# A change to a kernel

A Trainium2 kernel in raw Bass. Each change is traced through the code before it is run; then its result is given, and at the end why.

## The inputs

From the reference program:

~~~python
D_MODEL = 1024
BATCH = 1
SEQ = 256
DEPTH = 2
D_FF = 2816
CONV_K = 4
SSM_EXPAND = 2
SSM_INNER = SSM_EXPAND * D_MODEL
SSM_HEAD_DIM = 64
SSM_HEADS = SSM_INNER // SSM_HEAD_DIM
SSM_GROUPS = 4
SSM_STATE = 128
SSM_CONV_DIM = SSM_INNER + 2 * SSM_GROUPS * SSM_STATE
SSM_CHUNK = 128
DN_HEADS = 8
DN_HEAD_K = 128
DN_HEAD_V = 128
DN_K_DIM = DN_HEADS * DN_HEAD_K
DN_V_DIM = DN_HEADS * DN_HEAD_V
DN_CONV_DIM = 2 * DN_K_DIM + DN_V_DIM
DN_CHUNK = 64
IN_SPLIT_SIZES = (SSM_INNER, SSM_CONV_DIM, SSM_HEADS,
                  DN_CONV_DIM, DN_V_DIM, DN_HEADS, DN_HEADS,
                  D_MODEL, D_MODEL)
IN_DIM = sum(IN_SPLIT_SIZES)
EPS = 1e-6
HEAD_DIM = 64
N_HEADS_MOBA = 6
N_HEADS_MLA = 4
N_HEADS_FOX = 6
MOBA_BLOCK = 256
MOBA_TOPK = 3
MOBA_Q_BLOCK = 32
Q_BLOCK = 128
MLA_Q_RANK = 256
MLA_KV_RANK = 128
MLA_NOPE_DIM = 64
MLA_ROPE_DIM = 32
MLA_V_DIM = 64
MLA_QK_DIM = MLA_NOPE_DIM + MLA_ROPE_DIM
ROPE_THETA = 10000.0
T5_BUCKETS = 32
T5_MAX_DIST = 1024
def setup_inputs(seed=0):
    out = dict(first_inputs(seed))
    for name, value in second_inputs(seed + 1).items():
        if name != "x":
            out[name + "_2"] = value
    return out
def setup_inputs(seed=0):
    import zlib
    import numpy as np
    out = dict(_drawn_inputs(seed))
    spreads = {}
    factors = {'dn_norm': 4.252, 'ffn2_norm': 3.655, 'conv_b_2': 4.938, 'ssm_norm': 3.075}
    for name, (base, spread) in spreads.items():
        noise = np.random.default_rng([zlib.crc32(name.encode()), seed]).standard_normal(out[name].shape)
        drawn = base * np.exp(spread * noise) if base else spread * noise
        out[name] = __import__('jax').numpy.asarray(drawn.astype(out[name].dtype))
    for name, factor in factors.items():
        out[name] = (out[name] * factor).astype(out[name].dtype)
    return out
~~~

## The kernel

This version passes the check below. Parts that the changes do not touch are left out, as marked.

~~~python
from contextlib import ExitStack
from dataclasses import dataclass
import numpy as np
import concourse.bass as bass
from concourse import mybir
F32 = mybir.dt.float32
F32R = mybir.dt.float32r
ALU = mybir.AluOpType
FN = mybir.ActivationFunctionType
AX_X = mybir.AxisListType.X
P = 128
S = 256
# ... lines 13 to 19 left out
SI, SG, SH, SP, SN = 2048, 4, 32, 64, 128
HG = SH // SG
SCONV = SI + 2 * SG * SN
DH, DK = 8, 128
# ... lines 24 to 33 left out
AH, MH, XH_, HD = 6, 4, 6, 64
QR, KVR, ROPE = 256, 128, 32
QKD = 96
# ... lines 37 to 50 left out
PAR2, NPAR2 = table([("mix_pre", ND), ("mix_post", ND), ("ffn_pre", ND), ("ffn_post", ND), ("b_f", 1),
                     ("q_norm", QR // P), ("kv_norm", 1), ("cw", KC2 * 2 * NF), ("cb", 2 * NF)])
# ... lines 53 to 63 left out
        self.sem = k.ctx.enter_context(k.nc.semaphore(name))
        self.place = {step: i + 1 for i, step in enumerate(steps)}
        self.told = 0
    def on(self, rnd, step):
        return rnd * len(self.place) + self.place[step]
    def one(self, rnd, step):
        self.told += 1
        assert self.told == self.on(rnd, step), (self.sem, rnd, step, self.told)
        return 1
# ... lines 73 to 108 left out
def wide(mask, n, width=P):
    return mask.unsqueeze(1).to_broadcast([P, n, width])
# ... lines 111 to 117 left out
DELTA_PE = ("turned", "kk", "qk", "ut", "mp1", "mt1", "mu1", "mp2", "mt2", "mu2", "mp3", "mt3",
# ... lines 119 to 125 left out
class Memory:
    def __init__(self, nc):
        self.nc, self.at = nc, 2048
    def put(self, name, shape, dt=F32, past=0):
        n = 4
        for s in shape[1:]:
            n *= s
        unit = 1024 if n >= 1024 else 64
        self.at = -(-(self.at - past) // unit) * unit + past
        t = self.nc.alloc_sbuf_tensor_at(name, shape, dt, offset=self.at)
        self.at += -(-n // 32) * 32
        assert self.at <= 228160, (name, self.at)
        return t
class Kernel:
    def __init__(self, nc, ctx, io):
        self.nc, self.ctx, self.io, self.layer = nc, ctx, io, 0
        self.psum = ctx.enter_context(nc.psum_tensor("psum", [P, 8, 512], F32))
        sem = lambda name: ctx.enter_context(nc.semaphore(name))
# ... lines 144 to 154 left out
        self.rows_act, self.rows_dve = line("rows_act", ("eg", "dec")), line("rows_dve", ("gaps", "clamped"))
        self.bias_line_out, self.bias_in, self.stored = sem("bias_line_out"), sem("bias_in"), sem("out_stored")
        self.io_pe = line("turned_pe", ("x0", "x1", "x2", "x3", "out0", "out1"))
        self.io_dve = line("turned_dve", ("h0", "h1", "h2", "h3", "out0", "out1"))
        self.norm_act, self.norm_dve = line("norm_act", NORM_ACT), line("norm_dve", NORM_DVE)
        self.norm_pe = line("norm_pe", ("summed",))
        self.added = line("added", ("b0", "b1", "b2", "b3"))
        self.ffn_act, self.ffn_dve = line("ffn_act", ("gate", "hi")), line("ffn_dve", ("gs", "us", "mult", "lo"))
        self.conv_act, self.silu_act = line("conv_act", ("tap0", "tap1")), line("silu_act", ("out",))
        self.conv_dve = line("conv_dve", ("pad", "a0", "b0", "a1", "b1", "a2", "b2"))
        self.cgate_act, self.cup_act = line("cgate_act", ("tap0", "tap1")), line("cup_act", ("tap0", "tap1"))
        self.cgate_dve = line("cgate_dve", ("pad", "a0", "b0", "a1", "b1"))
        self.cup_dve = line("cup_dve", ("pad", "a0", "b0", "a1", "b1"))
        self.small_act = line("small_act", ("abs", "exp", "ln", "nega", "negd", "te", "beta", "abs2", "exp2", "ln2", "eg"))
        self.small_dve = line("small_dve", ("raw_a", "raw", "dt", "sp", "la", "ac", "g", "sp2", "scd", "gc", "bg",
                                            "cols"))
        self.small_pe = line("small_pe", ("turned",))
        self.unit_act, self.unit_dve = line("unit_act", ("out",)), line("unit_dve", ("out",))
# ... lines 173 to 180 stand in the diff
                                            "both2", "lo2", "d3", "both3", "lo3"))
        self.merge_act = line("merge_act", ("hi0", "hi1", "hi2", "hi3"))
        self.bias_pe, self.bias_dve = line("bias_pe", ("line", "flip")), line("bias_dve", ("copy", "neg"))
        self.bias_act = line("bias_act", ("t5",))
        self.qn_act, self.qn_dve = line("qn_act", ("sq", "ln", "rs", "hi")), line("qn_dve", ("scaled", "lo"))
        self.kn_act, self.kn_dve = line("kn_act", ("sq", "ln", "rs", "hi")), line("kn_dve", ("scaled", "lo"))
        self.lat_pe = line("latent_pe", ("q_sum", "kv_sum", "rot", "va", "vf"))
        self.lat_act = line("latent_act", ("abs", "exp", "ln", "km", "vm", "qm"))
        self.lat_dve = line("latent_dve", ("fg", "f", "logf", "scan", "cum", "neg", "rq", "qcos", "ksin", "kcos",
                                           "qrot", "krot", "va", "vf"))
        self.att = [tuple(line(f"attend{side}_{e}", steps) for e, steps in (
            ("pe", ("scores", "turned", "out")), ("act", ("p0", "p1", "p2", "p3", "pt")),
# ... lines 193 to 195 left out
        self.fin_act, self.fin_dve = line("final_act", ("sq0", "sq1", "sq2", "sq3")), line(
            "final_dve", ("h0", "h1", "h2", "h3"))
# ... lines 198 to 205 left out
    def bank(self, i):
        return self.psum[:, i, :]
# ... lines 208 to 211 left out
    def rs(self, n=2):
        return self.scale[:, 0, :].unsqueeze(1).to_broadcast([P, n, S])
def layout(k):
    m = Memory(k.nc)
    k.h, k.tmp = m.put("h", [P, ND, S]), m.put("tmp", [P, ND, S])
    k.xh, k.xl = m.put("x_hi", [P, ND, S], F32R, 192), m.put("x_lo", [P, ND, S], F32R, 192)
    k.scale, k.ones = m.put("rs", [P, 2, S]), m.put("ones", [P, P])
    k.eps, k.con0, k.one_row = m.put("eps", [P, 2]), m.put("con0", [P, NCON0]), m.put("one_row", [XH_, S])
    k.pv, k.pv2 = m.put("pv", [P, L, NPAR1]), m.put("pv2", [P, L, NPAR2])
    k.gb, k.ub = m.put("gate", [P, 2, 2 * S]), m.put("up", [P, 2, 2 * S])
    k.raw = [m.put(f"raw{i}", [P, BLK]) for i in range(RING)]
    k.hi = [m.put(f"w_hi{i}", [P, BLK], F32R) for i in range(RING)]
    k.lo = [m.put(f"w_lo{i}", [P, BLK], F32R) for i in range(RING)]
    k.con1 = m.put("con1", [P, NCON1])
    k.act, k.up = k.gb[:, 0, :], k.ub[:, 0, :]
    base = m.at
    k.hid_h, k.hid_l = m.put("hid_hi", [P, NF, S], F32R, 192), m.put("hid_lo", [P, NF, S], F32R, 192)
    late = m.at
    m.at = base
    k.nega = m.put("nega", [P, 2])
    k.cols, k.pad = m.put("cols", [P, 6 * SH + 8 * DH]), m.put("pad", [P, 2, 3 + S])
    yd = m.at
    k.yd_h, k.yd_l = m.put("yd_hi", [P, DH, S], F32R, 224), m.put("yd_lo", [P, DH, S], F32R, 224)
    after_yd, m.at = m.at, yd
    k.qk = m.put("qk_scales", [P, 2 * DH, S], F32, 224)
    at = m.at = max(m.at, after_yd)
    k.qkv = m.put("qkv", [P, 3 * DH, S], F32, 192)
    work = m.at
    k.xbc = k.qkv
    m.at = at
    k.ys_h = m.put("ys_hi", [P, SI // P, S], F32R, 192)
    m.at = work
    k.zd = m.put("zd", [P, DH, S])
    k.dn = {n: m.put("dn_" + n, [P, c]) for n, c in (("un", 1024), ("qd", 1024), ("kbg", 1024), ("kdec", 1024),
                                                    ("vb", 1024), ("kk", 512), ("aqk", 512), ("km", 512),
                                                    ("eg", DH * S), ("dec", DH * P), ("beta", DH * P))}
    last = m.at
    m.at = work
    k.sm = {n: m.put("ssm_" + n, [P, c]) for n, c in (("w", 2048), ("cs", 1024), ("cb", 512), ("bt", 2 * P),
                                                      ("xd", 1024), ("xe", 512))}
    k.sm["state"] = k.act
    k.spread = [m.put(f"ssm_spread{i}", [P, HG * S]) for i in range(2)]
    k.gates = m.put("gates", [P, 2 * ND, S])
    last = m.at = max(m.at, last)
    k.hs, k.hd = m.put("heads_ssm", [SH, 5, S]), m.put("heads_dn", [DH, 6, S])
    m.at = last
    k.z = m.put("z", [P, SI // P, S], F32, 192)
    m.at = last
    k.ys_l = m.put("ys_lo", [P, SI // P, S], F32R, 192)
    m.at = work
    k.mg_h, k.mg_l = m.put("merged_hi", [P, ND, S], F32R, 160), m.put("merged_lo", [P, ND, S], F32R, 160)
    m.at = late
    k.con2, k.t5 = m.put("con2", [P, NCON2]), m.put("t5_bias", [P, AH, S + P])
    after = m.at
    k.cont, k.relb = m.put("con_t5", [P, NCONT]), m.put("rel_bias", [32, AH])
    k.line_, k.slid = m.put("bias_line", [AH, S + P]), m.put("bias_slid", [P, AH, S])
    m.at = base
    k.qm, k.km, k.kr = m.put("q_mla", [P, MH, S]), m.put("k_mla", [P, MH, S]), m.put("k_rope", [P, 2, S])
    k.va, k.vf, k.vm = m.put("v_moba", [P, 2, 3 * P]), m.put("v_fox", [P, 2, 3 * P]), m.put("v_mla", [P, 2, S])
    k.abuf = [[m.put(f"{n}{i}", shape) for n, shape in (("scores", [P, 2, S + P]), ("probs_t", [P, 2, S + P]),
                                                       ("softmax", [P, 3, 4]))] for i in range(2)]
    k.dec = m.put("decay", [XH_, 4, S])
    k.lat_h, k.lat_l = m.put("latent_hi", [P, 3, S], F32R), m.put("latent_lo", [P, 3, S], F32R)
    assert m.at <= late
    m.at = after
    k.pa, k.pf = m.put("proj_a", [P, 12, S]), m.put("proj_f", [P, 9, S])
    m.at = after
    k.pads, k.y = m.put("pads2", [P, 4, 2 + S]), m.put("sums", [P, ND, S])
    m.at = max(m.at, after + 21 * S * 4)
    k.oin_h, k.oin_l = m.put("heads_hi", [P, ND, S], F32R, 192), m.put("heads_lo", [P, ND, S], F32R, 192)
    k.att_out = k.tmp
def chunk_parts(w, l, row, n, col, cols=None):
    w = w[l:l + 1]
    if cols is None:
# ... lines 286 to 289 left out
    return [((lambda r, a=a: r[:, :].rearrange("p (c n) -> p c n", c=4)[:, :, a * P:a * P + P]),
             whole[:, :, cols[a]:cols[a] + P].rearrange("o (c p) n -> p (o c) n", p=P)) for a in range(2)]
# ... lines 292 to 295 left out
class Plan:
    def __init__(self, k):
        self.k, self.rounds = k, {}
    def unit(self, w, l, col, nk, src, kind, arg, line, step, cols=None):
# ... lines 300 to 305 left out
        for c in range(0, nk, 4):
            n = min(4, nk - c)
            out.append(Block(chunk_parts(w, l, c * P, n, col, cols), n * 256, u, (*src, c, n), c == 0, c + n == nk))
# ... lines 309 to 328 left out
def weight_plan(k, io):
    p = Plan(k)
    x, hid, ys, yd, mg = (k.xh, k.xl), (k.hid_h, k.hid_l), (k.ys_h, k.ys_l), (k.yd_h, k.yd_l), (k.mg_h, k.mg_l)
    def adds(name, w, l, nk, src, nxt, scale):
        p.run(name, [p.unit(w, l, 256 * n, nk, src, "add", (n, nxt, scale), k.added, f"b{n}") for n in range(4)])
# ... lines 334 to 351 left out
    for l in range(L):
        ffn("ffn1", l, ("mix_norm", l))
        w = io["w_in"]
        p.run(f"mix_a{l}", [p.unit(w, l, None, ND, x, "small", (l,), k.small_dve, "raw", (COL_DT, COL_B))]
# ... lines 356 to 424 left out
def act_split(k, w):
    nc, b = k.nc, w.split
    w.split += 1
    if b < len(k.blocks):
# ... lines 429 to 432 left out
        nc.scalar.copy(k.hi[b % RING][:, 0:n], k.raw[b % RING][:, 0:n]).then_inc(k.hi_made, 1)
def lo_split(k, w, eng, by):
    b = w.split
    w.split += 1
    if b < len(k.blocks) and k.lo_by[b] == by:
        n = k.blocks[b].width
        eng.wait_ge(k.hi_made, b + 1)
        eng.tensor_tensor(k.lo[b % RING][:, 0:n], k.raw[b % RING][:, 0:n], k.hi[b % RING][:, 0:n].bitcast(F32),
                          ALU.subtract).then_inc(k.lo_made[by], 1)
# ... lines 442 to 497 left out
def act_stream(k, w, name, side=None):
# ... lines 499 to 504 left out
def dve_stream(k, w, name, side=None):
# ... lines 506 to 577 left out
    bank = k.bank(u.bank)
# ... lines 579 to 614 left out
        ins = nc.scalar.activation(k.xh[:, c, :], k.h[:, c, :], FN.Copy, scale=gain(c))
# ... lines 616 to 621 left out
        ins = nc.vector.scalar_tensor_tensor(k.xl[:, c, :], k.h[:, c, :], gain(c), k.xh[:, c, :].bitcast(F32),
                                             ALU.mult, ALU.subtract)
# ... lines 624 to 644 left out
def act_rsqrt(k, a, n, out, sums, width):
    nc = k.nc
    nc.scalar.activation(out, sums, FN.Ln, scale=1.0 / width, bias=k.eps[:, 0:1]).then_inc(a.sem, a.one(n, "ln"))
    nc.scalar.wait_ge(a.sem, a.on(n, "ln"))
    nc.scalar.activation(out, out, FN.Exp, scale=-0.5).then_inc(a.sem, a.one(n, "rs"))
# ... lines 650 to 663 left out
def act_add(k, w, u):
    p, nxt, scale = u.arg
# ... lines 666 to 672 left out
def dve_add(k, w, u):
    nc, (p, nxt, scale), n = k.nc, u.arg, u.rnd
    hb = flat(k.h[:, two(p), :])
    nc.vector.wait_ge(k.mm_done, u.done)
    nc.vector.scalar_tensor_tensor(hb, k.bank(u.bank), scale, hb, ALU.mult, ALU.add).then_inc(
# ... lines 678 to 692 left out
def act_hidden(k, u):
    nc, a, d, n = k.nc, k.ffn_act, k.ffn_dve, u.rnd
    i = u.arg[1]
    nc.scalar.wait_ge(d.sem, d.on(n, "mult"))
    nc.scalar.copy(flat(k.hid_h[:, two(i), :]), k.ub[:, n % 2, :]).then_inc(a.sem, a.one(n, "hi"))
# ... lines 698 to 708 left out
def dve_hidden(k, u):
# ... lines 710 to 715 left out
    nc.vector.tensor_tensor(up, up, g, ALU.mult).then_inc(d.sem, d.one(n, "mult"))
    yield
    nc.vector.wait_ge(a.sem, a.on(n, "hi"))
    nc.vector.tensor_tensor(flat(k.hid_l[:, two(i), :]), up, flat(k.hid_h[:, two(i), :]).bitcast(F32),
                            ALU.subtract).then_inc(d.sem, d.one(n, "lo"))
# ... lines 721 to 724 left out
def taps_act(k, a, n, d, taps, weight, bias, pad, acc):
    nc = k.nc
    nc.scalar.wait_ge(d.sem, d.on(n, "pad"))
    for j in range(2):
        nc.scalar.activation(acc[:, j, :], pad[:, j, taps - 1:taps - 1 + S], FN.Identity, scale=weight(j, taps - 1),
                             bias=bias(j) if bias else 0.0).then_inc(a.sem, a.one(n, f"tap{j}"))
def pad_dve(k, d, u, n, taps, pad, before):
# ... lines 732 to 735 left out
    nc.vector.tensor_tensor(pad[:, :, taps - 1:taps - 1 + S], pair(k.bank(u.bank)), k.rs(), ALU.mult).then_inc(
        d.sem, d.one(n, "pad"))
# ... lines 738 to 753 left out
def act_conv(k, w, u):
    nc, n, (c, dst), l = k.nc, u.rnd, u.arg, k.layer
    weight = lambda j, t: k.pv[:, l, PAR1[u.kind][0] + 4 * (c + j) + t:PAR1[u.kind][0] + 4 * (c + j) + t + 1]
    bias = lambda j: k.pv[:, l, PAR1["ssm_cb"][0] + c + j:PAR1["ssm_cb"][0] + c + j + 1]
# ... lines 758 to 768 left out
def dve_conv(k, w, u):
# ... lines 770 to 775 left out
    pad_dve(k, k.conv_dve, u, n, 4, k.pad, 1)
    yield
    taps_dve(k, k.conv_act, k.conv_dve, n, 4, weight, k.pad, pair(k.bank(u.bank)))
# ... lines 779 to 816 left out
def small_views(k):
    raw = flat(k.tmp[0:SH, :, :])
    dt, la, ac, te, sc = (k.hs[:, i, :] for i in range(5))
    beta, g, eg, bg, ed, scd = (k.hd[:, i, :] for i in range(6))
    return (raw[:, 0:2 * S], raw[0:DH, 2 * S:3 * S], raw[0:DH, S:2 * S], dt, la, ac, te, sc, beta, g, eg, bg, ed, scd)
def act_softplus(k, n, x, scratch, line, step, names):
# ... lines 823 to 826 left out
    nc.scalar.activation(scratch, scratch, FN.Exp, scale=-1.0).then_inc(a.sem, a.one(n, names[1]))
    nc.scalar.wait_ge(a.sem, a.on(n, names[1]))
    nc.scalar.activation(scratch, scratch, FN.Ln, bias=1.0).then_inc(a.sem, a.one(n, names[2]))
def act_small(k, n):
    nc, a, d = k.nc, k.small_act, k.small_dve
    raw, raw_a, raw_b, dt, la, ac, te, sc, beta, g, eg, bg, ed, scd = small_views(k)
# ... lines 833 to 836 left out
    nc.scalar.activation(k.nega[0:SH, 0:1], par1(k, "ssm_alog", rows=SH), FN.Exp).then_inc(a.sem, a.one(n, "nega"))
    nc.scalar.activation(k.nega[0:DH, 1:2], par1(k, "dn_alog", rows=DH), FN.Exp).then_inc(a.sem, a.one(n, "negd"))
    yield
    nc.scalar.wait_ge(d.sem, d.on(n, "ac"))
    for t in range(2):
        ins = nc.scalar.activation(te[:, tile(t)], ac[:, tile(t)], FN.Exp, scale=-1.0,
                                   bias=ac[:, t * P + P - 1:t * P + P])
# ... lines 844 to 850 left out
    for c in range(S // DC):
        s = slice(c * DC, c * DC + DC)
        nc.scalar.activation(ed[:, s], g[:, s], FN.Exp, scale=-1.0, bias=g[:, c * DC + DC - 1:c * DC + DC])
    nc.scalar.activation(eg, g, FN.Exp).then_inc(a.sem, a.one(n, "eg"))
# ... lines 855 to 860 left out
def dve_small(k, u):
    nc, a, d, n = k.nc, k.small_act, k.small_dve, u.rnd
    raw, raw_a, raw_b, dt, la, ac, te, sc, beta, g, eg, bg, ed, scd = small_views(k)
    nc.vector.wait_ge(k.mm_done, u.done)
    nc.vector.tensor_tensor(raw_a, k.bank(7)[0:DH, 0:S], k.scale[0:DH, 0, :], ALU.mult).then_inc(
        d.sem, d.one(n, "raw_a"))
    nc.vector.tensor_tensor(pair(raw), pair(k.bank(u.bank)[0:SH, :]),
                            k.scale[0:SH, 0, :].unsqueeze(1).to_broadcast([SH, 2, S]), ALU.mult).then_inc(
# ... lines 869 to 871 left out
    nc.vector.tensor_scalar(dt, raw[:, 0:S], par1(k, "ssm_dtb", rows=SH), None, ALU.add).then_inc(
# ... lines 873 to 878 left out
    nc.vector.tensor_scalar(la, dt, k.nega[0:SH, 0:1], -1.0, ALU.mult, ALU.mult).then_inc(d.sem, d.one(n, "la"))
    nc.vector.wait_ge(d.sem, d.on(n, "la"))
    for t in range(2):
        ins = nc.vector.tensor_tensor_scan(ac[:, tile(t)], k.ones[0:SH, :], la[:, tile(t)], 0.0, ALU.mult, ALU.add)
    ins.then_inc(d.sem, d.one(n, "ac"))
# ... lines 884 to 889 left out
    nc.vector.tensor_scalar(scd, g, k.nega[0:DH, 1:2], -1.0, ALU.mult, ALU.mult).then_inc(d.sem, d.one(n, "scd"))
    nc.vector.wait_ge(d.sem, d.on(n, "scd"))
    for c in range(S // DC):
        s = slice(c * DC, c * DC + DC)
        ins = nc.vector.tensor_tensor_scan(g[:, s], k.ones[0:DH, 0:DC], scd[:, s], 0.0, ALU.mult, ALU.add)
    ins.then_inc(d.sem, d.one(n, "gc"))
    yield
    nc.vector.wait_ge(a.sem, a.on(n, "eg"))
    nc.vector.tensor_tensor(bg, beta, eg, ALU.mult).then_inc(d.sem, d.one(n, "bg"))
    for _ in range(10):
        yield
    nc.vector.wait_ge(k.small_pe.sem, k.small_pe.on(n, "turned"))
    nc.vector.tensor_copy(k.cols[:, :], k.bank(6)[:, 0:6 * SH + 8 * DH]).then_inc(d.sem, d.one(n, "cols"))
    yield
def pe_small(k, n):
    nc = k.nc
    raw, raw_a, raw_b, dt, la, ac, te, sc, beta, g, eg, bg, ed, scd = small_views(k)
    for _ in range(16):
        yield
    nc.tensor.wait_ge(k.small_dve.sem, k.small_dve.on(n, "bg"))
    out = k.bank(6)
    for i, a in enumerate((dt, ac, te)):
        for t in range(2):
            nc.tensor.transpose(out[:, (2 * i + t) * SH:(2 * i + t + 1) * SH], a[:, tile(t)], k.ident(SH))
    for i, a in enumerate((g, beta, bg, ed)):
        for t in range(2):
            at = 6 * SH + (2 * i + t) * DH
            ins = nc.tensor.transpose(out[:, at:at + DH], a[:, tile(t)], k.ident(DH))
    ins.then_inc(k.small_pe.sem, k.small_pe.one(n, "turned"))
    yield
def scol(k, what, t, h, n=1):
    at = (2 * ("dt", "ac", "te").index(what) + t) * SH + h
    return k.cols[:, at:at + n]
def dcol(k, what, t, h, n=1):
    at = 6 * SH + (2 * ("g", "beta", "bg", "ed").index(what) + t) * DH + h
    return k.cols[:, at:at + n]
# ... lines 926 to 933 left out
        ins = nc.tensor.matmul(k.bank(4 + 2 * (p % 2) + which), k.ones[:, :], flat(qk_scratch(k, which, p)), start=True,
                               stop=True)
    ins.then_inc(k.qk_pe.sem, k.qk_pe.one(4 * l + p, "out"))
def act_qk_ln(k, l, p):
    nc = k.nc
    nc.scalar.wait_ge(k.qk_pe.sem, k.qk_pe.on(4 * l + p, "out"))
    for which in range(2):
        ins = nc.scalar.activation(flat(qk_scratch(k, which, p)), k.bank(4 + 2 * (p % 2) + which), FN.Ln, scale=1.0,
                                   bias=k.eps[:, 0:1])
    ins.then_inc(k.qk_ln.sem, k.qk_ln.one(4 * l + p, "out"))
def act_qk_exp(k, l, p):
    nc = k.nc
    nc.scalar.wait_ge(k.qk_ln.sem, k.qk_ln.on(4 * l + p, "out"))
    for which in range(2):
        a = flat(qk_scratch(k, which, p))
        ins = nc.scalar.activation(a, a, FN.Exp, scale=-0.5, bias=0.0 if which else k.eps[:, 1:2])
# ... lines 950 to 955 left out
        ins = nc.vector.tensor_tensor(a, a, qk_scratch(k, which, p), ALU.mult)
# ... lines 957 to 979 left out
class Pair:
    def __init__(self, k, h0, side):
# ... lines 982 to 984 left out
        self.eg, self.sdec, self.sbeta = (part(n, h0 // 2, DH // 2) for n in ("eg", "dec", "beta"))
        self.state = k.act[:, side * S:side * S + S]
# ... lines 987 to 990 left out
        self.bank = lambda i: k.bank(4 + 2 * side + i)
        self.a, self.b = (self.bank(i)[:, 0:4 * DC] for i in range(2))
        self.q, self.k, self.v = (lambda h, n=n: k.qkv[:, n * DH + h0 + h, :] for n in range(3))
        self.two = lambda n: k.qkv[:, n * DH + h0:n * DH + h0 + 2, :]
        self.o = k.qkv[:, h0:h0 + 2, :]
# ... lines 996 to 1001 left out
def cs(h, c):
# ... lines 1003 to 1005 left out
def pe_delta(k, r, h0, side):
    nc, (pe, act, dve, pool), d = k.nc, k.delta[side], Pair(k, h0, side)
# ... lines 1008 to 1013 left out
    nc.tensor.wait_ge(k.qk_dve.sem, k.qk_dve.on(4 * (r // 2) + h0 // 2, "out"))
# ... lines 1015 to 1022 left out
    ins.then_inc(pe.sem, pe.one(r, "turned"))
# ... lines 1024 to 1058 left out
        ins = nc.tensor.matmul(d.bank(0)[half(a), tile(i)], d.U[half(a), square(i)], d.vb[half(a), tile(i)], start=True,
                               stop=True, skip_group_check=True)
# ... lines 1061 to 1093 left out
        ins = nc.tensor.matmul(d.bank(1)[:, n * S:n * S + S], k.ones[:, :], d.work[:, n, :], start=True, stop=True,
                               skip_group_check=True)
# ... lines 1096 to 1100 left out
def act_rows(k, l):
    nc, a = k.nc, k.rows_act
    nc.scalar.wait_ge(k.gates_in, 80 * (l + 1))
    nc.scalar.activation(k.dn["eg"][:, :], k.dn["eg"][:, :], FN.Exp).then_inc(a.sem, a.one(l, "eg"))
    nc.scalar.wait_ge(k.rows_dve.sem, k.rows_dve.on(l, "clamped"))
    nc.scalar.activation(k.dn["dec"][:, :], k.dn["dec"][:, :], FN.Exp).then_inc(a.sem, a.one(l, "dec"))
def dve_rows(k, l):
    nc, d, dec = k.nc, k.rows_dve, k.dn["dec"]
    by = dcol(k, "g", 0, 0, 2 * DH).rearrange("p (t h) -> p h t", t=2)
    nc.vector.wait_ge(k.gates_in, 80 * (l + 1))
    nc.vector.wait_ge(k.small_dve.sem, k.small_dve.on(l, "cols"))
    view = dec[:, :].rearrange("p (h t j) -> p h t j", h=DH, t=2)
    nc.vector.tensor_tensor(view, view, by.unsqueeze(3).to_broadcast([P, DH, 2, DC]), ALU.subtract).then_inc(
        d.sem, d.one(l, "gaps"))
    nc.vector.wait_ge(d.sem, d.on(l, "gaps"))
    nc.vector.tensor_scalar(dec[:, :], dec[:, :], 0.0, None, ALU.min).then_inc(d.sem, d.one(l, "clamped"))
def act_delta(k, r, h0, side):
# ... lines 1118 to 1121 left out
    nc.scalar.copy(d.T, d.b).then_inc(act.sem, act.one(r, "t"))
    yield
    for level in range(1, LEVELS):
# ... lines 1125 to 1127 left out
        nc.scalar.copy(d.M, d.a).then_inc(act.sem, act.one(r, f"m{level}"))
# ... lines 1129 to 1131 left out
    for a, src, step in ((1, d.a, "wt1"), (0, d.b, "wt")):
        nc.scalar.copy(four(d.wt)[:, :, half(a)], four(src)).then_inc(act.sem, act.one(r, step))
# ... lines 1134 to 1147 left out
    nc.scalar.activation(d.high, d.bank(1), FN.Ln, scale=1.0 / DK, bias=k.eps[:, 0:1]).then_inc(
# ... lines 1149 to 1151 left out
    nc.scalar.activation(d.high, d.high, FN.Exp, scale=-0.5).then_inc(act.sem, act.one(r, "oex"))
# ... lines 1153 to 1155 left out
    nc.scalar.copy(k.yd_h[:, h0:h0 + 2, :], d.work[:, 2:4, :]).then_inc(act.sem, act.one(r, "hi"))
def dve_delta(k, r, h0, side):
# ... lines 1158 to 1161 left out
    nc.vector.wait_ge(k.qk_dve.sem, k.qk_dve.on(4 * (r // 2) + h0 // 2, "out"))
    nc.vector.tensor_tensor(d.qd, flat(d.two(0)), d.eg, ALU.mult).then_inc(dve.sem, dve.one(r, "qd"))
    nc.vector.wait_ge(pe.sem, pe.on(r, "turned"))
    for out, scale, src in ((d.kbg, "bg", 0), (d.kdec, "ed", 0), (d.vb, "beta", 1)):
        by = dcol(k, scale, 0, 0, 2 * DH).rearrange("p (t h) -> p h t", t=2)[:, h0:h0 + 2, :]
        ins = nc.vector.tensor_tensor(grid(out), grid(d.bank(src)),
                                      by.unsqueeze(3).to_broadcast([P, 2, 2, P]), ALU.mult)
# ... lines 1169 to 1172 left out
    nc.vector.wait_ge(k.rows_act.sem, k.rows_act.on(r // 2, "dec"))
# ... lines 1174 to 1183 left out
    nc.vector.tensor_tensor(four(d.U), wide(con1(k, "eye", 0, DC), 4, DC), four(d.U), ALU.subtract).then_inc(
# ... lines 1185 to 1188 left out
    for level in range(1, LEVELS):
        yield
        if level < LEVELS - 1:
            nc.vector.wait_ge(pe.sem, pe.on(r, f"mt{level}"))
            nc.vector.tensor_tensor(d.T, d.T, d.a, ALU.subtract).then_inc(dve.sem, dve.one(r, f"mt{level}"))
        nc.vector.wait_ge(pe.sem, pe.on(r, f"mu{level}"))
        nc.vector.tensor_tensor(d.U, d.U, d.b, ALU.subtract).then_inc(dve.sem, dve.one(r, f"mu{level}"))
# ... lines 1196 to 1200 left out
    for c in range(S // DC):
        t, rows = c // 2, chunk_rows(c)
        if c:
            nc.vector.wait_ge(pe.sem, pe.on(r, f"ws{c}"))
            un_c = d.un[rows, :].rearrange("p (h t v) -> p h t v", h=2, t=2)[:, :, t, :]
            nc.vector.tensor_tensor(un_c, un_c, d.ws_p[rows, :].rearrange("p (h v) -> p h v", h=2),
                                    ALU.subtract).then_inc(dve.sem, dve.one(r, f"new{c}"))
# ... lines 1208 to 1226 left out
    nc.vector.tensor_tensor(d.high, d.high, flat(k.zd[:, h0:h0 + 2, :]), ALU.mult).then_inc(
# ... lines 1228 to 1230 left out
    nc.vector.tensor_tensor(k.yd_l[:, h0:h0 + 2, :], d.work[:, 2:4, :], k.yd_h[:, h0:h0 + 2, :].bitcast(F32),
                            ALU.subtract).then_inc(dve.sem, dve.one(r, "lo"))
def pool_delta(k, r, h0, side):
    nc, (pe, act, dve, pool), d = k.nc, k.delta[side], Pair(k, h0, side)
# ... lines 1235 to 1257 left out
        for one in list(sides):
# ... lines 1259 to 1264 left out
class Heads:
    def __init__(self, k, g, side):
        n = HG // 2
        self.h0, self.c0 = g * HG + side * n, 4 * g + 2 * side
        part = lambda a: a[:, side * a.shape[1] // 2:(side + 1) * a.shape[1] // 2]
        self.w, self.cs, self.cb, self.bt = part(k.sm["w"]), part(k.sm["cs"]), part(k.sm["cb"]), part(k.sm["bt"])
        self.xd, self.xe, self.state = part(k.sm["xd"]), part(k.sm["xe"]), part(k.sm["state"])
        self.bank = lambda i: k.bank(4 + 2 * side + i)
        nx = SI // P
        self.B, self.C = k.xbc[:, nx + g, :], k.xbc[:, nx + SG + g, :]
        self.cb_p, self.xt_p, self.y_p = self.bank(0), self.bank(1), self.bank(1)
        self.ac, self.ac_in = part(k.spread[g % 2]), k.rows_in[g % 2]
        self.y = k.tmp[:, 2 * side:2 * side + 2, :]
HN = HG // 2
def per_head(a):
    return a.rearrange("p (h s) -> p h s", h=HN)
def pe_ssm(k, r, g, side):
    nc, (pe, act, dve, pool), b = k.nc, k.ssm[side], Heads(k, g, side)
    if g == 0:
        nc.tensor.wait_ge(k.silu_act.sem, k.silu_act.on((r // SG + 1) * NCONV // 2 - 1, "out"))
    if r:
        nc.tensor.wait_ge(dve.sem, dve.on(r - 1, "skip"))
# ... lines 1287 to 1291 left out
    nc.tensor.transpose(b.cb_p[:, tile(2)], b.B[:, 0:P], k.ident()).then_inc(pe.sem, pe.one(r, "cb"))
# ... lines 1293 to 1296 left out
    ins.then_inc(pe.sem, pe.one(r, "turned"))
    yield
    yield
    nc.tensor.wait_ge(dve.sem, dve.on(r, "xe"))
    nc.tensor.wait_ge(act.sem, act.on(r, "ea"))
    nc.tensor.matmul(b.bank(0)[:, 0:S], b.bt, b.xe, start=True, stop=True).then_inc(pe.sem, pe.one(r, "state"))
    yield
    nc.tensor.wait_ge(dve.sem, dve.on(r, "w"))
    nc.tensor.wait_ge(pool.sem, pool.on(r, "cs"))
    nc.tensor.wait_ge(act.sem, act.on(r, "state"))
    for c in range(HN // 2):
        part = lambda i, t: b.y_p[i * SP:i * SP + SP, c * S + t * P:c * S + t * P + P]
        for t in range(2):
            for i in range(2):
                h = 2 * c + i
                nc.tensor.matmul(part(i, t), b.xd[:, t * S + h * SP:t * S + h * SP + SP],
                                 b.w[:, h * S + t * P:h * S + t * P + P], start=True, stop=(t == 0),
                                 skip_group_check=True)
        for i in range(2):
            h = 2 * c + i
            ins = nc.tensor.matmul(part(i, 1), b.state[:, h * SP:h * SP + SP], b.cs[:, h * P:h * P + P], start=False,
# ... lines 1318 to 1323 left out
def act_rows_out(k, l):
    nc, out = k.nc, k.io["delta_rows"][l]
    nc.scalar.dma_start(k.io["rows"][l * SH:l * SH + SH, :], k.hs[:, 2, :]).then_inc(k.rows_out, 16)
# ... lines 1327 to 1331 left out
def act_delta_rows_in(k, l):
    nc, src = k.nc, k.io["delta_rows"][l]
    over = lambda row, rows: row.unsqueeze(0).to_broadcast([rows, row.shape[0]])
    nc.scalar.wait_ge(k.gates_out, 80 * (l + 1))
    nc.scalar.dma_start(k.dn["eg"][:, :], over(src[0], P)).then_inc(k.gates_in, 16)
    for i, name in ((1, "dec"), (2, "beta")):
        for a in range(2):
            nc.scalar.dma_start(k.dn[name][half(a), :], over(src[i, a * DH * P:(a + 1) * DH * P], DC)).then_inc(
                k.gates_in, 16)
def act_rows_in(k, l, g):
    first = l * SH + g * HG
    k.nc.scalar.wait_ge(k.rows_out, 16 * (l + 1))
    k.nc.scalar.dma_start(k.spread[g % 2][:, :].rearrange("p (h s) -> p h s", h=HG),
                          k.io["rows"][first:first + HG, :].unsqueeze(0).to_broadcast([P, HG, S])).then_inc(
                              k.rows_in[g % 2], 16)
def act_ssm(k, r, g, side):
# ... lines 1348 to 1379 stand in the diff
        c = slice(t * S, t * S + S)
        ins = nc.vector.tensor_tensor(per_head(b.xd[:, c]), per_head(b.xt_p[:, c]), over(scol(k, "dt", t, b.h0, HN)),
                                      ALU.mult)
        if t == 0:
            continue
        ins.then_inc(dve.sem, dve.one(r, "xd"))
    nc.vector.tensor_copy(b.bt, b.cb_p[:, tile(2)]).then_inc(dve.sem, dve.one(r, "bt"))
    nc.vector.tensor_tensor(b.cb.rearrange("p (t l) -> p t l", t=2),
                            b.cb_p[:, 0:2 * P].rearrange("p (t l) -> p t l", t=2), wide(con1(k, "causal"), 2),
                            ALU.mult).then_inc(dve.sem, dve.one(r, "cb"))
    nc.vector.wait_ge(dve.sem, dve.on(r, "xd"))
    nc.vector.tensor_tensor(per_head(b.xe), per_head(b.xd[:, 0:S]), over(scol(k, "te", 0, b.h0, HN)),
                            ALU.mult).then_inc(dve.sem, dve.one(r, "xe"))
    yield
    nc.vector.wait_ge(act.sem, act.on(r, "dec"))
    nc.vector.wait_ge(dve.sem, dve.on(r, "cb"))
    nc.vector.tensor_tensor(per_head(b.w), per_head(b.w), b.cb.unsqueeze(1).to_broadcast([P, HN, S]),
                            ALU.mult).then_inc(dve.sem, dve.one(r, "w"))
    yield
    yield
    yield
    nc.vector.wait_ge(pe.sem, pe.on(r, "y"))
    if r:
        nc.vector.wait_ge(k.tail_dve.sem, k.tail_dve.on(r - 1, "scaled"))
    for c in range(2):
        ins = nc.vector.scalar_tensor_tensor(b.y[:, c, :], k.xbc[:, b.c0 + c, :], par1(k, "ssm_d", b.c0 + c),
                                             b.y_p[:, c * S:c * S + S], ALU.mult, ALU.add)
    ins.then_inc(dve.sem, dve.one(r, "skip"))
    nc.vector.wait_ge(dve.sem, dve.on(r, "skip"))
    if g == 0:
        nc.vector.wait_ge(k.unit_act.sem, k.unit_act.on(r // SG * NPLAIN + (SI + DH * DK) // 256 - 1, "out"))
    nc.vector.tensor_tensor(b.y, b.y, k.z[:, b.c0:b.c0 + 2, :], ALU.mult).then_inc(dve.sem, dve.one(r, "z"))
def pool_ssm(k, r, g, side):
    nc, (pe, act, dve, pool), b = k.nc, k.ssm[side], Heads(k, g, side)
    yield
    yield
    nc.gpsimd.wait_ge(act.sem, act.on(r, "ea"))
    nc.gpsimd.tensor_tensor(per_head(b.cs), per_head(b.cs), wide(b.C[:, P:S], HN), ALU.mult).then_inc(
        pool.sem, pool.one(r, "cs"))
    yield
def act_tail(k, r, g):
    nc, a, d = k.nc, k.tail_act, k.tail_dve
    y, work = k.tmp[:, 0:4, :], k.tmp[:, 4:8, :]
    for side in range(2):
        dve = k.ssm[side][2]
# ... lines 1425 to 1432 left out
    nc.scalar.activation(k.scale[:, 1, :], k.bank(6)[:, S:2 * S], FN.Ln, scale=1.0 / 512, bias=k.eps[:, 0:1]).then_inc(
        a.sem, a.one(r, "ln"))
    nc.scalar.wait_ge(a.sem, a.on(r, "ln"))
    nc.scalar.activation(k.scale[:, 1, :], k.scale[:, 1, :], FN.Exp, scale=-0.5).then_inc(a.sem, a.one(r, "rs"))
# ... lines 1437 to 1439 left out
    nc.scalar.copy(k.ys_h[:, 4 * g:4 * g + 4, :], work).then_inc(a.sem, a.one(r, "hi"))
def dve_tail(k, r, g):
# ... lines 1442 to 1446 left out
    for c in range(4):
        ins = nc.vector.scalar_tensor_tensor(work[:, c, :], y[:, c, :], par1(k, "ssm_norm", 4 * g + c), k.scale[:, 1, :],
# ... lines 1449 to 1452 left out
    nc.vector.tensor_tensor(k.ys_l[:, 4 * g:4 * g + 4, :], work, k.ys_h[:, 4 * g:4 * g + 4, :].bitcast(F32),
                            ALU.subtract).then_inc(d.sem, d.one(r, "lo"))
def pe_tail(k, r, g):
# ... lines 1456 to 1460 left out
    act = k.ssm[1][1]
    nc.tensor.wait_ge(act.sem, act.on(min(r + 1, SG * (r // SG) + SG - 1), "state"))
    for c in range(4):
        ins = nc.tensor.matmul(k.bank(6)[:, S:2 * S], k.ones[:, :], work[:, c, :], start=(c == 0), stop=(c == 3),
                               skip_group_check=True)
    ins.then_inc(k.tail_pe.sem, k.tail_pe.one(r, "sum"))
    yield
def ssm_groups(heads, tail, k, l):
    behind = None
    for g in range(SG):
# ... lines 1471 to 1488 left out
def dve_merge(k, u):
# ... lines 1490 to 1498 left out
    nc.vector.tensor_tensor(flat(k.mg_l[:, two(n), :]), t, flat(k.mg_h[:, two(n), :]).bitcast(F32),
                            ALU.subtract).then_inc(m.sem, m.one(r, f"lo{n}"))
    return
    yield
def act_merge(k, u):
    nc, m, a, (n,), r = k.nc, k.merge_dve, k.merge_act, u.arg, u.rnd
    nc.scalar.wait_ge(m.sem, m.on(r, f"both{n}"))
    nc.scalar.copy(k.mg_h[:, two(n), :], k.tmp[:, two(n), :]).then_inc(a.sem, a.one(r, f"hi{n}"))
    return
    yield
def pe_mixer1(k, w, l, n):
# ... lines 1510 to 1516 left out
    pe_stream(k, w, f"branch_s{l}", lambda c: (k.tail_dve, SG * l + c // 4, "lo"))
# ... lines 1518 to 1554 left out
def pe_layer1(k, w, l):
# ... lines 1556 to 1561 left out
    bias = pe_bias(k)
# ... lines 1563 to 1665 left out
        ins = nc.scalar.copy(k.t5[:, h, S:S + P], b[:, P:S])
# ... lines 1667 to 1683 left out
        ins = nc.tensor.matmul(k.bank(4 + h // 2)[:, (h % 2) * S:(h % 2) * S + S], flip, k.slid[:, h, :], start=True,
                               stop=True, skip_group_check=True)
    ins.then_inc(k.bias_pe.sem, k.bias_pe.one(0, "flip"))
    yield
def dve_bias(k):
# ... lines 1689 to 1692 left out
    nc.vector.tensor_copy(k.line_[:, :], k.bank(7)[0:AH, 0:S + P]).then_inc(d.sem, d.one(0, "copy"))
    nc.vector.wait_ge(d.sem, d.on(0, "copy"))
# ... lines 1695 to 1703 left out
def dve_rope(k, u):
    nc, bank = k.nc, k.bank(u.bank)
    nc.vector.wait_ge(k.mm_done, u.done)
    nc.vector.tensor_tensor(k.kr[64:96, 0, :], bank[64:96, 0:S], k.scale[64:96, 0, :], ALU.mult)
    nc.vector.tensor_tensor(k.pf[:, 8, :], bank[:, S:2 * S], k.scale[:, 0, :], ALU.mult).then_inc(
# ... lines 1709 to 1711 left out
def dve_forget(k, r, done):
    nc, d = k.nc, k.lat_dve
    nc.vector.wait_ge(k.mm_done, done)
    nc.vector.tensor_tensor(k.dec[:, 0, :], k.bank(7)[0:XH_, 0:S], k.scale[0:XH_, 0, :], ALU.mult).then_inc(
# ... lines 1716 to 1718 left out
def act_small_norm(k, r, src, chunks, a, d, total, dst):
# ... lines 1720 to 1725 left out
    nc.scalar.copy(k.lat_h[:, dst:dst + chunks, :], k.tmp[:, 0:chunks, :]).then_inc(a.sem, a.one(r, "hi"))
    yield
def dve_small_norm(k, r, src, chunks, gain, a, d, dst):
# ... lines 1729 to 1731 left out
        ins = nc.vector.scalar_tensor_tensor(k.tmp[:, c, :], src[:, c, :], gain(c), k.scale[:, 1, :], ALU.mult,
                                             ALU.mult)
# ... lines 1734 to 1736 left out
    nc.vector.tensor_tensor(k.lat_l[:, dst:dst + chunks, :], k.tmp[:, 0:chunks, :],
                            k.lat_h[:, dst:dst + chunks, :].bitcast(F32), ALU.subtract).then_inc(d.sem, d.one(r, "lo"))
    yield
def act_aside(k, r):
# ... lines 1741 to 1751 left out
    nc.scalar.activation(sc, sc, FN.Exp, scale=-1.0).then_inc(a.sem, a.one(r, "exp"))
    nc.scalar.wait_ge(a.sem, a.on(r, "exp"))
    nc.scalar.activation(sc, sc, FN.Ln, bias=1.0).then_inc(a.sem, a.one(r, "ln"))
    yield
def dve_aside(k, r):
# ... lines 1757 to 1765 left out
    nc.vector.scalar_tensor_tensor(f, f, 0.0, sc, ALU.min, ALU.subtract).then_inc(d.sem, d.one(r, "logf"))
# ... lines 1767 to 1777 left out
        ins = nc.tensor.matmul(k.bank(7)[:, 0:S], k.ones[:, :], k.tmp[:, j, :], start=(j == 0), stop=(j == 1))
# ... lines 1779 to 1787 left out
def pe_mixer2(k, w, l, n):
# ... lines 1789 to 1793 left out
        ins = three(nc, k.bank(7)[0:XH_, 0:S], hi[:, at], lo[:, at], k.xh[:, kc, :], k.xl[:, kc, :], kc == 0,
                    kc == ND - 1)
# ... lines 1796 to 1825 left out
    def turned(step, src, banks):
# ... lines 1827 to 1850 left out
def act_mixer2(k, w, l):
# ... lines 1852 to 1863 left out
    nc.scalar.copy(k.km[0:HD, :, :], k_p[0:HD, :].rearrange("p (h s) -> p h s", h=MH)).then_inc(a.sem, a.one(r, "km"))
    nc.scalar.copy(flat(k.vm[:, :, :]), v_p).then_inc(a.sem, a.one(r, "vm"))
    nc.scalar.copy(k.qm[0:QKD, :, :], q_p[0:QKD, :].rearrange("p (h s) -> p h s", h=MH)).then_inc(
        a.sem, a.one(r, "qm"))
    act_stream(k, w, f"att_g{l}")
    def heads_in(p):
        for side in range(2):
            dve = k.att[side][2]
            nc.scalar.wait_ge(dve.sem, dve.on(4 * l + p, "out"))
        nc.scalar.copy(k.oin_h[:, two(p), :], k.att_out[:, two(p), :]).then_inc(
# ... lines 1874 to 1882 left out
def dve_mixer2(k, w, l):
# ... lines 1884 to 1899 left out
    def heads_in(p):
        nc.vector.wait_ge(k.oin_act.sem, k.oin_act.on(r, f"hi{p}"))
        nc.vector.tensor_tensor(k.oin_l[:, two(p), :], k.att_out[:, two(p), :], k.oin_h[:, two(p), :].bitcast(F32),
                                ALU.subtract).then_inc(k.oin_dve.sem, k.oin_dve.one(r, f"lo{p}"))
# ... lines 1904 to 1916 left out
        ins = nc.vector.tensor_copy(dst[:, t, :], k.bank(banks[t])[:, 0:3 * P])
# ... lines 1918 to 1937 left out
        ins = nc.vector.tensor_tensor(k.km[rr, h, :], k.kr[rr, 0, :], k.kr[rr, 1, :], ALU.add)
# ... lines 1939 to 1962 left out
def pe_attend(k, r, n, side):
# ... lines 1964 to 1966 left out
    bank = lambda i: k.bank(4 + 2 * side + i)
# ... lines 1968 to 1991 left out
    ins.then_inc(pe.sem, pe.one(r, "turned"))
# ... lines 1993 to 2002 left out
def act_attend(k, r, n, side):
    nc, (pe, act, dve), (s, pt, red) = k.nc, k.att[side], k.abuf[side]
    bank = lambda i: k.bank(4 + 2 * side + i)
# ... lines 2006 to 2014 left out
    nc.scalar.wait_ge(pe.sem, pe.on(r, "turned"))
    for h in range(2):
        ins = nc.scalar.copy(pt[:, h, :], bank(h)[:, 0:S + P])
    ins.then_inc(act.sem, act.one(r, "pt"))
    yield
def dve_attend(k, r, n, side):
    nc, (pe, act, dve), (s, pt, red) = k.nc, k.att[side], k.abuf[side]
    kind, c = PAIRS[2 * n + side]
    bank = lambda i: k.bank(4 + 2 * side + i)
    scale = float(QKD if kind == "mla" else HD) ** -0.5
    yield
    nc.vector.wait_ge(pe.sem, pe.on(r, "scores"))
    for h in range(2):
        bias = k.t5[:, 2 * c + h, :] if kind == "moba" else con2(k, "mask")
        nc.vector.scalar_tensor_tensor(s[:, h, :], bank(h)[:, 0:S + P], scale, bias, ALU.mult, ALU.add).then_inc(
# ... lines 2030 to 2041 left out
        ins = nc.vector.tensor_scalar(s[:, h, o:o + keys], s[:, h, o:o + keys], red[:, 2, a:a + 1], None, ALU.mult)
# ... lines 2043 to 2103 left out
        nc.scalar.wait_ge(k.up_dve.sem, k.up_dve.on(n - 2, "mult"))
    nc.scalar.activation(k.gb[:, n % 2, :], acc, FN.Gelu_apprx_tanh).then_inc(k.up_act.sem, k.up_act.one(n, "gelu"))
def act_conv_up(k, u):
# ... lines 2107 to 2113 left out
    nc.scalar.wait_ge(k.up_dve.sem, k.up_dve.on(n, "mult"))
    nc.scalar.copy(flat(k.hid_h[:, two(i), :]), k.ub[:, n % 2, :]).then_inc(k.up_act.sem, k.up_act.one(n, "hi"))
# ... lines 2116 to 2122 left out
def dve_conv_up(k, u):
# ... lines 2124 to 2134 left out
    nc.vector.tensor_tensor(out, acc, k.gb[:, n % 2, :], ALU.mult).then_inc(d.sem, d.one(n, "mult"))
# ... lines 2136 to 2138 left out
    nc.vector.tensor_tensor(flat(k.hid_l[:, two(i), :]), out, flat(k.hid_h[:, two(i), :]).bitcast(F32),
                            ALU.subtract).then_inc(d.sem, d.one(n, "lo"))
# ... lines 2141 to 2334 left out
~~~

## The check

Each version is built for the chip and then run in the instruction-level simulator with its race detector on. The run must end, and the outputs must be finite and agree with the reference within bounds. A version can fail by a data race, a semaphore race, a deadlock, NaN or inf, wrong values, a read of memory that it has not written, or a refusal by the build. The simulator fills memory that was never written with NaN and refuses most reads of bytes that still belong to an earlier tile.

## Change 1, to the kernel above

~~~diff
--- before.py
+++ after.py
@@ -173,8 +173,8 @@
         self.delta = [tuple(line(f"delta{side}_{e}", steps) for e, steps in (
             ("pe", DELTA_PE), ("act", DELTA_ACT), ("dve", DELTA_DVE), ("pool", DELTA_POOL))) for side in range(2)]
         self.ssm = [tuple(line(f"ssm{side}_{e}", steps) for e, steps in (
-            ("pe", ("cb", "turned", "state", "y")), ("act", ("ea", "dec", "state")),
-            ("dve", ("clamped", "xd", "bt", "cb", "xe", "w", "skip", "z")), ("pool", ("cs",)))) for side in range(2)]
+            ("pe", ("cb", "turned", "state", "y")), ("act", ("ea", "gaps", "dec", "state")),
+            ("dve", ("xd", "bt", "cb", "xe", "w", "skip", "z")), ("pool", ("cs",)))) for side in range(2)]
         self.tail_act, self.tail_pe = line("tail_act", ("sq", "ln", "rs", "hi")), line("tail_pe", ("sum",))
         self.tail_dve = line("tail_dve", ("scaled", "lo"))
         self.merge_dve = line("merge_dve", ("s0", "s1", "s2", "s3", "d0", "both0", "lo0", "d1", "both1", "lo1", "d2",
@@ -1348,32 +1348,31 @@
     nc, (pe, act, dve, pool), b = k.nc, k.ssm[side], Heads(k, g, side)
     yield
     nc.scalar.wait_ge(b.ac_in, 16 * (r // 2 + 1))
+    if g == 0:
+        nc.scalar.wait_ge(k.small_dve.sem, k.small_dve.on(r // SG, "cols"))
     if r:
         nc.scalar.wait_ge(pe.sem, pe.on(r - 1, "y"))
     nc.scalar.activation(per_head(b.cs), per_head(b.ac)[:, :, P:S], FN.Exp).then_inc(act.sem, act.one(r, "ea"))
-    nc.scalar.wait_ge(dve.sem, dve.on(r, "clamped"))
-    nc.scalar.activation(b.w, b.w, FN.Exp).then_inc(act.sem, act.one(r, "dec"))
-    if side == 1 and g + 2 < SG:
-        for pe, act, dve, pool in k.ssm:
-            nc.scalar.wait_ge(act.sem, act.on(r, "ea"))
-            nc.scalar.wait_ge(dve.sem, dve.on(r, "clamped"))
-        act_rows_in(k, r // SG, g + 2)
-    yield
-    nc.scalar.wait_ge(pe.sem, pe.on(r, "state"))
-    nc.scalar.copy(b.state, b.bank(0)[:, 0:S]).then_inc(act.sem, act.one(r, "state"))
-    yield
-    yield
-    yield
-def dve_ssm(k, r, g, side):
-    nc, (pe, act, dve, pool), b = k.nc, k.ssm[side], Heads(k, g, side)
-    yield
-    nc.vector.wait_ge(b.ac_in, 16 * (r // 2 + 1))
     for h in range(HN):
         for t in range(2):
             o = slice(h * S + t * P, h * S + t * P + P)
-            ins = nc.vector.tensor_scalar(b.w[:, o], b.ac[:, o], scol(k, "ac", t, b.h0 + h), 0.0, ALU.subtract,
-                                          ALU.min)
-    ins.then_inc(dve.sem, dve.one(r, "clamped"))
+            ins = nc.scalar.activation(b.w[:, o], b.ac[:, o], FN.Relu, scale=-1.0, bias=scol(k, "ac", t, b.h0 + h))
+    ins.then_inc(act.sem, act.one(r, "gaps"))
+    nc.scalar.wait_ge(act.sem, act.on(r, "gaps"))
+    nc.scalar.activation(b.w, b.w, FN.Exp, scale=-1.0).then_inc(act.sem, act.one(r, "dec"))
+    if side == 1 and g + 2 < SG:
+        for pe, act, dve, pool in k.ssm:
+            nc.scalar.wait_ge(act.sem, act.on(r, "gaps"))
+        act_rows_in(k, r // SG, g + 2)
+    yield
+    nc.scalar.wait_ge(pe.sem, pe.on(r, "state"))
+    nc.scalar.copy(b.state, b.bank(0)[:, 0:S]).then_inc(act.sem, act.one(r, "state"))
+    yield
+    yield
+    yield
+def dve_ssm(k, r, g, side):
+    nc, (pe, act, dve, pool), b = k.nc, k.ssm[side], Heads(k, g, side)
+    yield
     nc.vector.wait_ge(pe.sem, pe.on(r, "turned"))
     over = lambda a: a.unsqueeze(2).to_broadcast([P, HN, SP])
     for t in range(2):
~~~

### Trace

1. The hunks in order.
 - Lines 173-180: the `ssm` lines change. `act` becomes `("ea", "gaps", "dec", "state")`, and `dve` loses `"clamped"` and has seven steps.
 - `act_ssm`: a new wait on `small_dve` "cols" when `g == 0`. Eight Relu activations read `b.ac` and `k.cols` and write `b.w`. A wait on "gaps" is added, and the Exp gets `scale=-1.0`. The guard before `act_rows_in` now waits on "gaps" for both sides.
 - `dve_ssm`: the wait on `b.ac_in`, the eight `tensor_scalar` writes of `b.w` and the "clamped" increment are removed.
 - No PSUM bank, shape or allocation changes.

2. Do the step counters still agree with emission? `one` asserts `self.told == self.on(rnd, step)`. ACT emits ea, gaps, dec, state, so r=0 gives 1, 2, 3, 4, r=3 gives 13 to 16 and r=7 gives 29 to 32. DVE emits xd, bt, cb, xe, w, skip, z, which gives 1 to 7 at r=0 and 50 to 56 at r=7. The waits outside the hunk (`act.on(r, "ea")`, `"dec"`, `"state"`, `dve.on(r, "xe")`, `"w"`, `"skip"`) are looked up by name, so they move with the tables. The printed "clamped" uses that remain belong to `rows_dve`, a separate line. Closed.

3. Is the arithmetic the same? Before, w = min(ac_l - ac_s, 0), then Exp. Now Relu(-1·ac_l + ac_s) = max(ac_s - ac_l, 0), the exact negative of the old value. `FN.Exp, scale=-1.0` then gives exp(min(ac_l - ac_s, 0)). The Trainium skill (ScalarE: Activation LUTs) gives func(scale·in + bias), which is this form. The upper side stays clamped at exp(0)=1, so nothing overflows before the causal mask in `cb`.

4. Are operands and coverage legal? `scol(k, "ac", t, b.h0 + h)` is a [128,1] F32 SBUF view, allowed as a per-partition bias. For g=0, side 1, h0=4: with t=1, h=3 the column is (2·1+1)·32+7 = 103, inside the 256 of `cols`. For g=3, side 1 the last one is 96+31 = 127, still the "ac" block. `o` runs over 0:128, 128:256, up to 896:1024, and the side's half of w and of `spread` is 1024 wide. Every element that Exp reads is therefore written first. Relu is in every table set according to the same page, so the active set also has it.

5. Who writes `cols` before ACT reads it? DVE does, with `tensor_copy(k.cols[:, :], ...)` and "cols", the last of 12 steps. `k.small_dve.on(r // SG, "cols")` is 12 for r=0 and 24 for r=4. Both sides make the wait at g=0, and later groups follow on the same queue. Could this wait deadlock? `dve_rows` already waits for the same value before the delta work, and "cols" needs PE "turned", which needs "bg" and ACT "eg", all of the small stage. Nothing there waits for an SSM step.

6. Could `cols` be overwritten while ACT still reads it? The layer-1 copy waits for PE `turned`, which waits for "bg". "bg" waits for the layer-1 small-line ACT "eg", later on the ACT queue than the layer-0 SSM reads, and that queue is strict FIFO by the Trainium skill. The hidden buffer at `base` also overlays `cols`; its `hid_h` part is written by ACT's own copies, which come after ACT's waits on "gaps" and so after the Relu reads. Closed.

7. Is `b.w` free when ACT writes it? Its last users in group r-1 are the DVE multiply ("w") and the PE matmuls ("y"). PE waits for "w" before those matmuls, and ACT waits `pe.on(r - 1, "y")` before ea and therefore before Relu. For r=1 and r=7 this covers both.

8. At r=0 there is no "y" wait, and `ssm_w` is put from `work` on, exactly over `zd`: [P, 2048] F32 is 8192 bytes and so is [P, 8, 256]. Formerly DVE both read `zd` in delta and wrote w. Can ACT now overtake the DVE read `tensor_tensor(d.high, d.high, flat(k.zd[...]))`? ACT's delta step "hi" copies `d.work[:, 2:4, :]`, the gated result. The lines linking `d.high` to that copy (1228-1230 and 1153-1155) are left out. The value copied must contain the zd product, because `yd_l` is formed from the same `d.work` after it. The data dependence therefore needs ACT to follow that DVE read for each pair. That ACT runs all delta pairs before SSM is also unprinted, but the existing ACT `ea` write of `b.cs`, from 8192 bytes past the start of `ssm_w`, overlays `dn_un` and already rests on it. No printed line opens a gap. The same chain holds for r=4.

9. Inside ACT: Relu writes w, and Exp reads it in place. The "gaps" increment sits on the eighth activation and `wait_ge(act.sem, act.on(r, "gaps"))` stands before Exp. The earlier seven precede it on a strict FIFO engine. Ea and Relu both only read `b.ac`. Closed by that wait.

10. Is the refill of `spread` still guarded? `act_rows_in(k, l, g+2)` overwrites `spread[g % 2]`. The readers are now ea and the eight Relus of both sides, all on ACT. The loop waits for "gaps" on `k.ssm[0]` and `k.ssm[1]`, and gaps follows ea on each side. After the loop `pe` and `act` are bound to side 1, which is the current side, so the following `pe.on(r, "state")` is the intended one.

11. Does the load semaphore stay sound? ACT waits `16 * (r // 2 + 1)`: 16 for r=0,1, 32 for r=2,3, 48 for r=4,5 and 64 for r=6,7, one semaphore per parity. The next DMA on a semaphore is issued by ACT after its waits for the previous full count, so two loads do not fill one count.

12. What depended on the removed DVE wait? DVE no longer reads `b.ac`. Its first write, xd, lies at 15360 to 19456 from the start of `ssm_w` and spread0 begins at 21504, so it does not meet the DMA. The old delta operands there are read by PE, and DVE still waits for `pe.on(r, "turned")`, behind PE's earlier matmuls. Layer 1's DVE writes over the spread area follow its waits on ACT "dec", and each "dec" follows the load wait. The ordering is kept transitively.

13. Could the schedule now cycle? ACT has lost a wait on DVE and gained only "cols" and its own "gaps". DVE waits for "dec", which needs the load, the previous "y" and "gaps". PE "state" needs xe and ea. PE "y" needs w, cs and state. No new edge goes back to a later step, and the yields are unchanged in number in both functions.

14. The weighing: names, arithmetic, buffer reuse and waits all close. The riskiest new access is ACT's Relu write of `b.w`. For r>0 other than r=4 it is closed by `wait_ge(pe.sem, pe.on(r - 1, "y"))`, and at r=0 and r=4 it rests on the ACT delta "hi" copy being behind the zd product, which is partly unprinted. The new read of `k.cols` is closed by the "cols" wait. The forecast is that the version passes.

Verdict before the run: it passes the check (chance of passing: 90 in 100).

### Result

The version passed the check. It also gave the right result on a Trainium2 chip.

## Why change 1 passed

A near version produced NaN or inf:

~~~text
NonfiniteError: dt.float32@ssm_spread0_104_set+1536:[[2048, 128], [1, 128]]_acted has 121 nonfinite elements, 0.738525390625%
~~~

From that version to this one (the hunks that bear on the fault; 5 others are left out):

~~~diff
--- before.py
+++ after.py
@@ -1361,9 +1357,11 @@
         for t in range(2):
             o = slice(h * S + t * P, h * S + t * P + P)
-            ins = nc.scalar.activation(b.w[:, o], b.ac[:, o], FN.Exp, bias=k.minus[:, t * SH + b.h0 + h:t * SH + b.h0 + h + 1])
-    ins.then_inc(act.sem, act.one(r, "dec"))
+            ins = nc.scalar.activation(b.w[:, o], b.ac[:, o], FN.Relu, scale=-1.0, bias=scol(k, "ac", t, b.h0 + h))
+    ins.then_inc(act.sem, act.one(r, "gaps"))
+    nc.scalar.wait_ge(act.sem, act.on(r, "gaps"))
+    nc.scalar.activation(b.w, b.w, FN.Exp, scale=-1.0).then_inc(act.sem, act.one(r, "dec"))
     if side == 1 and g + 2 < SG:
         for pe, act, dve, pool in k.ssm:
-            nc.scalar.wait_ge(act.sem, act.on(r, "dec"))
+            nc.scalar.wait_ge(act.sem, act.on(r, "gaps"))
         act_rows_in(k, r // SG, g + 2)
     yield
@@ -1395,6 +1393,6 @@
     nc.vector.wait_ge(act.sem, act.on(r, "dec"))
     nc.vector.wait_ge(dve.sem, dve.on(r, "cb"))
-    nc.vector.scalar_tensor_tensor(per_head(b.w), per_head(b.w), 1.0, b.cb.unsqueeze(1).to_broadcast([P, HN, S]),
-                                   ALU.min, ALU.mult).then_inc(dve.sem, dve.one(r, "w"))
+    nc.vector.tensor_tensor(per_head(b.w), per_head(b.w), b.cb.unsqueeze(1).to_broadcast([P, HN, S]),
+                            ALU.mult).then_inc(dve.sem, dve.one(r, "w"))
     yield
     yield
~~~

The easiest place to break was the sign of the exponent above the causal diagonal. `ac` is a running sum of negative `la` values, so for a target l before a source s the gap ac_l - ac_s is positive and can be large. `FN.Relu, scale=-1.0, bias=scol(k, "ac", t, b.h0 + h)` gives max(ac_s - ac_l, 0). `activation(b.w, b.w, FN.Exp, scale=-1.0)` then has an argument of at most 0 and a result of at most 1.

The near version applied `FN.Exp` directly with `bias=k.minus[...]` and capped afterwards with `ALU.min` against 1.0. Its message names a [128, 128] read of `ssm_spread0` from 1536. In elements that is likely the t=0 slice of side 1, h=2 (1024 + 512), a block crossing the diagonal. It reports 121 of 16384 elements nonfinite in the activation's result, so the run stopped at Exp, before the cap. The rule comes from the message and the code: the checker examines each activation result, so a later `min` does not excuse an inf. Whether that cap would have rescued the values on a chip is not run.

The new Relu reads of `k.cols` rest on the "cols" wait; reuse of `b.w` in later groups rests on `pe.on(r - 1, "y")`.

The trace in hindsight. Step 3 decided it: it placed the clamp before Exp, "so nothing overflows before the causal mask", which is the very point where the near version stopped. Recounted and right: columns 103 and 127, counters 29 to 32 and 50 to 56, "cols" at 12 and 24, and, from the start of `ssm_w`, `xd` at 15360 to 19456. Step 14 ranked the `b.w` write at r=0 as the main risk, a doubt separate from the clamp. Step 8 rested on left-out lines for the order of delta and SSM work on ACT; the pass in the simulator with its race detector settles that doubt for the checker, and the chip run gave the right result.

To carry over. When a clamp moves to another engine, check that the clamp still comes before the exponential, including for elements that a later mask discards, because the checker examines each activation result.
